# A change to a kernel

A Trainium2 kernel in raw Bass for eight cores. Each change is traced through the code before it is run; then its result is given, and at the end why.

## The inputs

From the reference program:

~~~python
D_MODEL = 1024
BATCH = 8
SEQ = 4096
DEPTH = 1
HEAD_DIM = 128
HEADS_PER_GROUP = 4
DILATED_GROUPS = ((128, 1), (512, 4), (2048, 16))
N_GROUPS = 3
N_ATTN_HEADS = N_GROUPS * HEADS_PER_GROUP
ATTN_WIDTH = N_ATTN_HEADS * HEAD_DIM
ATTN_OUT_WIDTH = HEADS_PER_GROUP * HEAD_DIM
BLOCK = 128
CONV_WIDTH = D_MODEL
CONV_K = 3
D_FF = 4 * D_MODEL
N_MOD = 6
IN_COLS = 3 * ATTN_WIDTH + 3 * CONV_WIDTH + 2 * D_MODEL
EPS = 1e-6
NEG_INF = -1e30
kernel_name = "hybrid_dilated_attn_shortconv_gated_block"
def setup_inputs(seed: int = 0) -> dict:
    key = jax.random.key(seed)
    ks = jax.random.split(key, 16)
    f32 = jnp.float32
    nrm = lambda k, shape, s: jax.random.normal(k, shape, f32) * s
    return {
        "x": jax.random.normal(ks[0], (BATCH, SEQ, D_MODEL), f32),
        "c": jax.random.normal(ks[1], (BATCH, D_MODEL), f32),
        "w_ada": nrm(ks[2], (DEPTH, D_MODEL, N_MOD * D_MODEL), D_MODEL ** -0.5),
        "b_ada": nrm(ks[3], (DEPTH, N_MOD * D_MODEL), 0.01),
        "g_norm_mix": 1.0 + nrm(ks[4], (DEPTH, D_MODEL), 0.02),
        "w_in": nrm(ks[5], (DEPTH, D_MODEL, IN_COLS), D_MODEL ** -0.5),
        "b_gate": nrm(ks[6], (DEPTH, 2 * D_MODEL), 0.01),
        "conv_w": nrm(ks[7], (DEPTH, CONV_K, CONV_WIDTH), CONV_K ** -0.5),
        "w_branch_attn": nrm(ks[8], (DEPTH, ATTN_OUT_WIDTH, D_MODEL), ATTN_OUT_WIDTH ** -0.5),
        "w_branch_conv": nrm(ks[9], (DEPTH, CONV_WIDTH, D_MODEL), CONV_WIDTH ** -0.5),
        "w_out": nrm(ks[10], (DEPTH, D_MODEL, D_MODEL), D_MODEL ** -0.5),
        "g_norm_mlp": 1.0 + nrm(ks[11], (DEPTH, D_MODEL), 0.02),
        "w_mlp_in": nrm(ks[12], (DEPTH, D_MODEL, D_FF), D_MODEL ** -0.5),
        "w_mlp_out": nrm(ks[13], (DEPTH, D_FF, D_MODEL), D_FF ** -0.5),
        "g_norm_final": 1.0 + nrm(ks[14], (D_MODEL,), 0.02),
    }
~~~

## The kernel

This version passes the check below. Parts that the changes do not touch are left out, as marked.

~~~python
import numpy as np
import concourse.bass as bass
import concourse.mybir as mybir
from concourse.alu_op_type import AluOpType as ALU
from concourse.bass_utils import run_bass_kernel_spmd
F32 = mybir.dt.float32
BF16 = mybir.dt.bfloat16
AF = mybir.ActivationFunctionType
D = 1024
S = 4096
NT = S // 128
KC = D // 128
DFF = 4096
IN_COLS = 9728
EPS = 1e-6
DIL = (1, 4, 16)
N_HEADS = 12
HEADS = [(j, g) for j in range(4) for g in range(3)]
NEG = -30000.0
ROWB = 415 * 512
LEAD = 18
PAIRS = ((0, 2), (2, 1), (3, 2), (5, 1), (6, 2), (8, 2), (10, 2), (12, 2), (14, 2))
class Kernel:
    def __init__(self):
        nc = self.nc = bass.Bass('TRN2', target_bir_lowering=False)
        self.big = nc.alloc_sbuf_tensor('big', [128, ROWB // 4], F32)
        self.ps = [nc.alloc_psum_tensor('ps%d' % b, [128, 512], F32) for b in range(8)]
        self.full = [nc.alloc_semaphore('bank%d_full' % b) for b in range(8)]
        self.free = [nc.alloc_semaphore('bank%d_free' % b) for b in range(8)]
        self.count = [0] * 8
        self.slot = {}
        self.turn = 0
        self.names = {}
        self.dram()
        self.sbuf()
    def sem(self, name):
        if name not in self.names:
            self.names[name] = self.nc.alloc_semaphore(name)
        return self.names[name]
    def dram(self):
        nc = self.nc
        io = self.io = {}
        for name, shape in (('x', [S, D]), ('ccol', [128, 8]), ('w_ada', [12, 128, 8, 512]), ('cols', [128, 48]),
# ... lines 44 to 47 left out
            io[name] = nc.dram_tensor(name, list(shape), F32, kind='ExternalInput').ap()
        io['out'] = nc.dram_tensor('out', [S, D], F32, kind='ExternalOutput').ap()
        for name, shape, dt in (('x1s', [S, D], F32), ('gbd', [2, 128, D], F32), ('fd', [16, 128, 32, 256], BF16),
                                ('hTd', [8, 128, 8, 512], BF16), ('h2d', [8, 128, 8, 512], BF16),
                                ('vd', [N_HEADS, 128, 32, 128], BF16), ('od', [4, 128, S], BF16)):
            io[name] = nc.dram_tensor(name, list(shape), dt, kind='Internal').ap()
    def f32(self, kb, n, parts=128):
        o = int(kb * 1024)
        assert o % 64 == 0 and o + 4 * n <= ROWB, (kb, n)
        return self.big[0:parts, o // 4: o // 4 + n]
    def bf16(self, kb, n):
        o = int(kb * 1024)
        assert o % 64 == 0 and o + 2 * n <= ROWB, (kb, n)
        return self.big[:, o // 4: o // 4 + n // 2].bitcast(BF16)
    def psf(self, b):
        return self.ps[b][:, :]
    def psb(self, b):
        return self.ps[b][:, :].bitcast(BF16)
    def sbuf(self):
        f32, bf16 = self.f32, self.bf16
        self.idb = bf16(207, 128)
        self.modc = f32(207.25, 32)
        self.onesb = bf16(0.25, 128)
        self.ones32 = f32(0.5, 128)
        self.bgate = f32(1.125, 16)
# ... lines 73 to 80 left out
        self.fx = [f32(68 + 4 * i, D) for i in range(4)]
        self.fxn = [bf16(84 + 2 * i, D) for i in range(4)]
        self.fjunk = bf16(92, D)
        self.id32 = f32(94, 128)
        self.wst = [f32(k, 8 * 512).rearrange('p (k n) -> p k n', k=8) for k in (100, 116, 180, 140)]
        self.acca = [[f32(k + 2 * e, 512) for e in range(2)] for k in (132, 136, 196, 200)]
        self.wv = [bf16(156 + 8 * i, 8 * 512).rearrange('p (k n) -> p k n', k=8) for i in range(3)]
        self.vst = [bf16(100 + 4 * i, 4 * 4 * 128).rearrange('p (j b e) -> p j b e', j=4, b=4) for i in range(8)]
        self.oTs = bf16(68, S)
        self.acc = f32(100, 2 * S).rearrange('p (c t) -> p c t', c=2)
        self.qT = [bf16(132, S), bf16(156, S)]
        self.kT = [bf16(140, S), bf16(164, S)]
        self.vt = [bf16(k, S).rearrange('p (b e) -> p b e', b=32) for k in (148, 172)]
        self.wq = [bf16(180 + 4 * i, 8 * 256).rearrange('p (k m n) -> p k m n', k=8, m=2) for i in range(2)]
        self.PT = [bf16(188 + i, 512) for i in range(3)]
        self.bias4 = [f32(192 + 2 * i, 512) for i in range(2)]
        self.sbt = [f32(196 + 2 * i, 512) for i in range(3)]
        self.gst = [f32(68 + 2 * i, 512) for i in range(2)]
        self.brow = [f32(72 + 2 * i, 512, 1) for i in range(2)]
        self.adst = [f32(76 + 8 * i, 4 * 512).rearrange('p (k n) -> p k n', k=4) for i in range(2)]
        self.tmpb = [f32(k, 512) for k in (92, 202, 204)]
        self.accb = [f32(94 + 2 * i, 512) for i in range(3)]
        self.wc = [bf16(k, 3 * 8 * 512).rearrange('p (m k n) -> p m k n', m=3, k=8) for k in (76, 4)]
        self.wgt = [[bf16(k, n * 256).rearrange('p (k n) -> p k n', n=256) for k, n in parts]
                    for parts in (((36, 12), (42, 16)), ((132, 12), (138, 16)), ((50, 12), (146, 16)), ((100, 12), (106, 16)))]
        self.wo = bf16(114, 8 * D).rearrange('p (k n) -> p k n', k=8)
        self.hc = [bf16(k, 8 * 512).rearrange('p (k t) -> p k t', k=8) for k in (28, 156)]
        self.yT = bf16(180, 8 * 512).rearrange('p (k t) -> p k t', k=8)
        self.ccs = f32(56, 512)
        self.ub = [f32(58 + 2 * i, 512) for i in range(2)]
        self.z = f32(62, 514)
# ... lines 112 to 135 left out
    def take(self, E, key, b=None):
        if b is None:
            b = self.turn % 8
            self.turn += 1
        n = self.count[b]
        self.count[b] += 1
        self.slot[key] = (b, n)
        if n:
            E.wait_ge(self.free[b], n)
        return b
    def fill(self, E, key):
        b = (0, 1, 7)[self.turn % 3]
        self.turn += 1
        return self.take(E, key, b)
    def wait_full(self, E, key):
        b, n = self.slot[key]
        E.wait_ge(self.full[b], n + 1)
        return b
    def wait_free(self, E, key):
        b, n = self.slot[key]
        E.wait_ge(self.free[b], n + 1)
    def pe(self, E):
        sem, full, psf, psb = self.sem, self.full, self.psf, self.psb
# ... lines 159 to 191 left out
        for gp in range(192):
# ... lines 193 to 242 left out
    def v_units(self, c):
        if c == 8:
            return [(2, 1, r) for r in range(16)]
        units = [(0, 4 * c + i, 0) for i in range(4)] + [(1, c, r) for r in range(4)]
        if 3 <= c <= 6:
            units += [(2, 0, 4 * (c - 3) + i) for i in range(4)]
        return units
    def v_rows(self, g, n, r, k):
        d = DIL[g]
        h, st = divmod(n * 128 * d + r, 2048)
        return self.hT[:, h, k, st:st + 127 * d + 1:d]
    def h_chunk(self, c):
        return self.hT[:, c // 4, :, (c % 4) * 512:(c % 4) * 512 + 512]
    def v_group(self, c, u):
        return (0, 2, 4, 6, 9, 12, 15, 18, 20)[c] + u // 4
    def conv_units(self, gp):
        n, c = LEAD, gp - 192 + LEAD
        return range((c * 24 + n - 1) // n, ((c + 1) * 24 + n - 1) // n) if c >= 0 else ()
    def pe_ada(self, E, q):
        E.wait_ge(self.sem('adB'), 15 * q + 15)
        b = self.fill(E, ('ada', q))
        if q < 4:
            E.wait_ge(self.sem('brow%d' % (q % 2)), 16 * (q // 2 + 1))
            E.matmul(self.psf(b), lhsT=self.ones32, rhs=self.accb[q % 3], start=True, stop=False)
            mm = E.matmul(self.psf(b), lhsT=self.ones32[0:1, 0:128], rhs=self.brow[q % 2], start=False, stop=True)
        else:
            for i in range(4):
                mm = E.matmul(self.psf(b)[:, i:i + 1], lhsT=self.accb[q % 3][:, i * 128:(i + 1) * 128],
                              rhs=self.ones32[:, 0:1], start=True, stop=True)
        mm.then_inc(self.full[b], 1)
    def pe_proj(self, E, hi, n):
        tc, m = divmod(n, 2)
        w = self.wq[hi % 2]
        if n == 0:
            E.wait_ge(self.sem('wq%d' % (hi % 2)), 16 * (hi // 2 + 1))
        b = self.fill(E, ('qk', hi, n))
        for k in range(8):
            mm = E.matmul(self.psf(b), lhsT=w[:, k, m, :], rhs=self.h_chunk(tc)[:, k, :], start=k == 0, stop=k == 7)
        mm.then_inc(self.full[b], 1)
    def pair(self, gp):
        hi, pm = divmod(gp, 16)
        nb = (S // DIL[HEADS[hi][1]]) // 128
        return hi, 2 * pm, 1 if (2 * pm) % nb == 0 else 0
    def v_at(self, hi, qb):
        d = DIL[HEADS[hi][1]]
        r, n = divmod(qb, (S // d) // 128)
        return self.vt[hi % 2][:, n * d + r, :]
    def pe_scores(self, E, gp):
        hi, qb, s0 = self.pair(gp)
        qT, kT = self.qT[hi % 2], self.kT[hi % 2]
        if gp % 16 == 0:
# ... lines 294 to 296 left out
        sc = self.psf(b)
        if not s0:
            E.matmul(sc[:, 0:128], lhsT=kT[:, (qb - 1) * 128:qb * 128], rhs=qT[:, qb * 128:(qb + 1) * 128],
                     start=True, stop=True)
        E.matmul(sc[:, 128:384], lhsT=kT[:, qb * 128:(qb + 1) * 128], rhs=qT[:, qb * 128:(qb + 2) * 128],
                 start=True, stop=True)
        mm = E.matmul(sc[:, 384:512], lhsT=kT[:, (qb + 1) * 128:(qb + 2) * 128],
                      rhs=qT[:, (qb + 1) * 128:(qb + 2) * 128], start=True, stop=True)
        mm.then_inc(self.full[b], 1)
    def pe_pv(self, E, gp):
        hi, qb, s0 = self.pair(gp)
        if gp % 16 == 0:
            E.wait_ge(self.sem('vt%d' % (hi % 2)), 16 * (hi // 2 + 1))
        E.wait_ge(self.sem('pt'), gp + 1)
        b = self.take(E, ('pv', gp), 5 + gp % 2)
        pb = self.psf(b)
        pt = self.PT[gp % 3]
        pt4 = pt.rearrange('p (b t q) -> p b t q', b=2, t=2)
        E.matmul(pb[:, 0:256], lhsT=self.v_at(hi, qb), rhs=pt[:, 128:384], start=True, stop=False)
        if not s0:
            E.matmul(pb[:, 0:128], lhsT=self.v_at(hi, qb - 1), rhs=pt[:, 0:128], start=False, stop=False)
        E.matmul(pb[:, 128:256], lhsT=self.v_at(hi, qb + 1), rhs=pt[:, 384:512], start=False, stop=True)
        if not s0:
            E.matmul(pb[:, 256:512], lhsT=self.onesb, rhs=pt4[:, :, 0, :], start=True, stop=False)
            mm = E.matmul(pb[:, 256:512], lhsT=self.onesb, rhs=pt4[:, :, 1, :], start=False, stop=True)
        else:
            E.matmul(pb[:, 256:512], lhsT=self.onesb, rhs=pt4[:, :, 1, :], start=True, stop=False)
            mm = E.matmul(pb[:, 384:512], lhsT=self.onesb, rhs=pt[:, 256:384], start=False, stop=True)
        mm.then_inc(self.full[b], 1)
    def pe_conv(self, E, t, n, bank):
        c, m = divmod(n, 3)
        if m == 0 and c == 0:
            E.wait_ge(self.sem('hc%d' % (t % 2)), 16 * (t // 2 + 1))
        if t == 0 and m == 0 and c % 4 == 0:
            E.wait_ge(self.sem('wc%d' % (c // 4)), 16)
        b = bank(E, (('cc', 'cx', 'cb')[m], t, c))
        for k in range(8):
            mm = E.matmul(self.psf(b), lhsT=self.wc[c // 4][:, (1, 2, 0)[m], k, (c % 4) * 128:(c % 4) * 128 + 128],
                          rhs=self.hc[t % 2][:, k, :], start=k == 0, stop=k == 7)
        mm.then_inc(self.full[b], 1)
    def pe_gate(self, E, t, f):
        self.pe_sigmoids(E, t, f)
        self.pe_branches(E, t, f)
    def pe_sigmoids(self, E, t, f):
        (wb, wg), c = self.wgt[f // 2], slice(128 * (f % 2), 128 * (f % 2) + 128)
        h = self.hc[t % 2]
        if t == 0 and f % 2 == 0:
            E.wait_ge(self.sem('wg%d' % (f // 2)), 32)
        for m, name in ((0, 'ga'), (8, 'gb')):
            b = self.take(E, (name, t, f))
            for k in range(8):
                mm = E.matmul(self.psf(b), lhsT=wg[:, m + k, c], rhs=h[:, k, :], start=k == 0, stop=k == 7)
            mm.then_inc(self.full[b], 1)
# ... lines 350 to 363 left out
    def pe_out(self, E, t, i):
        if i == 0:
            E.wait_ge(self.sem('mrg'), 8 * (t + 1))
            if t == 0:
                E.wait_ge(self.sem('wo'), 16)
        for half in range(2):
            b = self.take(E, ('o', t, i, half))
            for f in range(8):
                mm = E.matmul(self.psf(b), lhsT=self.mrg[:, f, i * 128:(i + 1) * 128],
                              rhs=self.wo[:, f, half * 512:(half + 1) * 512], start=f == 0, stop=f == 7)
            mm.then_inc(self.full[b], 1)
    def pe_flip(self, E, t):
        E.wait_ge(self.sem('xn2'), 4 * (t + 1))
        for kp in range(4):
            b = self.take(E, ('h2', t, kp))
            for kk in range(2):
                for i in range(4):
                    c0 = kk * 512 + i * 128
                    k = kp * 2 + kk
                    mm = E.transpose(out=self.psb(b)[:, c0:c0 + 128], in_=self.xn[i][:, k * 128:(k + 1) * 128],
                                     identity=self.idb)
            mm.then_inc(self.full[b], 1)
# ... lines 386 to 390 left out
        for name, wi, hi, bank in (('P1', 0, 0, 'a'), ('P6', 4, 4, 'x'), ('P2', 1, 1, 'a'), ('P7', 5, 5, 'x'),
                                   ('P5', 3, 3, 'y'), ('P4', 2, 6, 'x'), ('P3', 6, 2, 'y')):
# ... lines 393 to 429 left out
    def act(self, E):
        sem, free = self.sem, self.free
        E.wait_ge(sem('small'), 80)
        E.activation(out=self.c_sig, in_=self.c_sb, func=AF.Sigmoid).then_inc(sem('csig'), 1)
# ... lines 434 to 449 left out
        for gp in range(192):
# ... lines 451 to 467 left out
            if g == 0 and (hi == 0 or pm >= 8):
                b = self.wait_full(E, ('pv', gp))
                if hi:
                    E.wait_ge(sem('oT'), 8 * j)
# ... lines 472 to 506 left out
    def act_norm(self, E, g):
        E.wait_ge(self.sem('xo_add'), 4 * g + 4)
        for r in range(2):
            q = 2 * g + r
            if q:
                E.wait_ge(self.sem('sq3'), q)
            E.activation(out=self.junk2, in_=self.xo[q % 4], func=AF.Square,
                         accum_out=self.stat[q][:, 0:1]).then_inc(self.sem('sq3'), 1)
        for r in range(2):
            q = 2 * g + r
            E.wait_ge(self.sem('var3'), q + 1)
            E.activation(out=self.stat[q][:, 4:5], in_=self.stat[q][:, 0:1], func=AF.Sqrt).then_inc(self.sem('sd3'), 1)
    def act_row(self, E, i):
        st = self.stat[i]
        E.wait_ge(self.sem('fx%d' % (i % 4)), 16 * (i // 4 + 1))
        E.activation(out=self.fjunk, in_=self.fx[i % 4], func=AF.Square, accum_out=st[:, 0:1]).then_inc(self.sem('sq'), 1)
        E.wait_ge(self.sem('var'), i + 1)
        E.activation(out=st[:, 2:3], in_=st[:, 1:2], func=AF.Sqrt).then_inc(self.sem('sd'), 1)
    def act_hT(self, E, c):
        if c == 0:
            E.wait_ge(self.sem('modc'), 2)
        for kp in range(2):
            b = self.wait_full(E, ('xT', c, kp))
            for kk in range(2):
                k = kp * 2 + kk
                op = E.activation(out=self.h_chunk(c)[:, k, :], in_=self.psb(b)[:, kk * 512:(kk + 1) * 512], func=AF.Identity,
                                  bias=self.modc[:, 8 + k:9 + k], scale=self.modc[:, k:k + 1])
            op.then_inc(self.free[b], 1)
    def act_v(self, E, c, u):
        gi = self.v_group(c, u)
        b = self.wait_full(E, ('v', c, u))
        if gi >= 8:
            E.wait_ge(self.sem('vst%d' % (gi % 8)), 16 * (gi // 8))
        E.activation(out=self.vst[gi % 8][:, :, u % 4, :], in_=self.psf(b).rearrange('p (j e) -> p j e', j=4),
                     func=AF.Copy).then_inc(self.free[b], 1)
    def act_bias(self, E, hi):
        j, g = HEADS[hi]
        if hi >= 2:
            self.wait_free(E, ('sc', (hi - 2) * 16 + 15))
        E.dma_start(out=self.bias4[hi % 2], in_=self.io['abias'][4 * g + j]).then_inc(self.sem('bias%d' % (hi % 2)), 16)
    def qk_view(self, hi, n):
        tc, m = divmod(n, 2)
        d = DIL[HEADS[hi][1]]
        dst = (self.qT, self.kT)[m][hi % 2].rearrange('p (r l) -> p r l', r=d)
        return dst[:, :, tc * (512 // d):(tc + 1) * (512 // d)]
    def act_proj(self, E, hi, n):
        b = self.wait_full(E, ('qk', hi, n))
        if n < 2 and hi == 1:
            self.wait_full(E, ('v', 8, 15))
        if n < 2 and hi >= 2:
            self.wait_full(E, ('sc', (hi - 2) * 16 + 15))
        E.activation(out=self.qk_view(hi, n), in_=self.psf(b).rearrange('p (m r) -> p r m', r=DIL[HEADS[hi][1]]),
                     func=AF.Copy, scale=float(128 ** -0.5) if n % 2 == 0 else 1.0).then_inc(self.free[b], 1)
    def act_exp(self, E, gp):
        hi, qb, s0 = self.pair(gp)
        v = slice(s0 * 128, 512)
        if gp >= 3:
            self.wait_full(E, ('pv', gp - 3))
        self.wait_free(E, ('sc', gp))
        E.activation(out=self.PT[gp % 3][:, v], in_=self.sbt[gp % 3][:, v], func=AF.Exp).then_inc(self.sem('pt'), 1)
    def act_ada(self, E, q):
        b = self.wait_full(E, ('ada', q))
        if q >= 2:
            E.wait_ge(self.sem('gst%d' % (q % 2)), 16)
        E.activation(out=self.gst[q % 2], in_=self.psf(b), func=AF.Copy).then_inc(self.free[b], 1)
    def act_den(self, E, j, s):
        if s == 0:
            self.wait_free(E, ('pv', 48 * j + 46))
            self.wait_free(E, ('pv', 48 * j + 47))
        den = self.acc[:, 1, s * 512:(s + 1) * 512]
        E.activation(out=den, in_=den, func=AF.Ln).then_inc(self.sem('ln'), 1)
        E.wait_ge(self.sem('ln'), 8 * j + s + 1)
        E.activation(out=den, in_=den, func=AF.Exp, scale=-1.0).then_inc(self.sem('rden'), 1)
    def act_conv(self, E, t, n):
# ... lines 581 to 587 left out
        else:
            self.wait_free(E, ('cx',) + divmod(v - 1, 8))
        if t >= 2 and c == 0:
            E.wait_ge(self.sem('h2d'), 16 * (t - 1))
        E.activation(out=self.ccs, in_=self.psf(b), func=AF.Copy).then_inc(self.free[b], 1)
    def act_gate(self, E, t, f):
        v = t * 8 + f
        b = self.wait_full(E, ('ga', t, f))
        if v >= 2:
            E.wait_ge(self.sem('mrg'), v - 1)
        if v == 1:
            E.wait_ge(self.sem('oT'), 32)
        E.activation(out=self.sa[v % 2], in_=self.psf(b), func=AF.Sigmoid,
                     bias=self.bgate[:, f:f + 1]).then_inc(self.free[b], 1)
        b = self.wait_full(E, ('gb', t, f))
        E.activation(out=self.sb[v % 2], in_=self.psf(b), func=AF.Sigmoid,
                     bias=self.bgate[:, 8 + f:9 + f]).then_inc(self.free[b], 1)
    def act_squares(self, E, t):
        sums = self.stat[t]
        if t:
            self.wait_full(E, ('h2', t - 1, 3))
        else:
            E.wait_ge(self.sem('od3b'), 16)
        for i in range(4):
            E.wait_ge(self.sem('x1'), (t * 4 + i) * 2 + 2)
            E.activation(out=self.xn[i], in_=self.xt[i], func=AF.Square,
                         accum_out=sums[:, i:i + 1]).then_inc(self.sem('sq2'), 1)
    def act_sd2(self, E, t):
        sums = self.stat[t]
        E.wait_ge(self.sem('var2'), t + 1)
        E.activation(out=sums[:, 4:8], in_=sums[:, 0:4], func=AF.Sqrt).then_inc(self.sem('sd2'), 1)
    def act_flip(self, E, t):
        if t < 7:
# ... lines 621 to 631 left out
    def act_p1(self, E, n):
        G, i = divmod(n, 8)
        for s in range(2):
            b = self.wait_full(E, ('P1', G, 2 * i + s))
            if n:
                E.wait_ge(self.sem('relu'), 8 * n - 2)
            E.activation(out=self.pv1[s][0], in_=self.psf(b), func=AF.Copy).then_inc(self.free[b], 1)
    def act_mlp_in(self, E, G, i):
# ... lines 640 to 642 left out
        for m, (name, at) in enumerate((('P2', None), ('P5', 2), ('P4', 0), ('P3', 1))):
            if m == 3 and n < 31:
                self.act_p1(E, n + 1)
            for s in range(2):
# ... lines 647 to 650 left out
                elif k >= 2:
                    E.wait_ge(self.sem('sq_f'), 6 * n + (2 * m + s - 3 if m else 0))
                if m == 0:
                    b = self.wait_full(E, (name, G, p))
# ... lines 655 to 659 left out
    def dve(self, E):
        sem, free = self.sem, self.free
        E.wait_ge(sem('small'), 80)
        E.tensor_copy(out=self.idb, in_=self.id32).then_inc(sem('consts'), 1)
        E.memset(self.onesb, 1.0).then_inc(sem('consts'), 1)
        E.memset(self.ones32, 1.0).then_inc(sem('consts'), 1)
        E.wait_ge(sem('csig'), 1)
        E.tensor_tensor(out=self.cact, in0=self.c_sb, in1=self.c_sig, op=ALU.mult).then_inc(sem('cact'), 1)
# ... lines 668 to 674 left out
        ps = self.psf(b)
        E.tensor_tensor(out=self.modc[:, 8:16], in0=ps[:, 0:8], in1=self.cols[:, 16:24], op=ALU.add).then_inc(sem('modc'), 1)
        self.dve_scale(E, self.modc[:, 0:8], ps[:, 8:16], self.cols[:, 24:32], self.cols[:, 0:8], b)
        self.dve_hT(E, 0)
# ... lines 679 to 694 left out
        for gp in range(192):
# ... lines 696 to 712 left out
            elif hi and pm < 8:
                b = self.wait_full(E, ('pv', gp))
                E.wait_ge(sem('oT'), 8 * (j - 1) + pm // 2 + 1)
                E.tensor_copy(out=self.acc[:, :, pm * 256:(pm + 1) * 256],
                              in_=self.psf(b).rearrange('p (c t) -> p c t', c=2)).then_inc(free[b], 1)
# ... lines 718 to 754 left out
    def dve_var(self, E, i):
        st = self.stat[i]
        E.wait_ge(self.sem('sq'), i + 1)
        E.tensor_scalar(out=st[:, 1:2], in0=st[:, 0:1], scalar1=1.0 / D, scalar2=EPS, op0=ALU.mult,
                        op1=ALU.add).then_inc(self.sem('var'), 1)
    def dve_row(self, E, i):
        st = self.stat[i]
        c, r = divmod(i, 4)
        E.wait_ge(self.sem('sd'), i + 1)
        E.reciprocal(out=st[:, 3:4], in_=st[:, 2:3]).then_inc(self.sem('rstd'), 1)
        if c and r < 3:
            E.wait_ge(self.sem('xTd'), 3 * (c - 1) + r + 1)
        if c and r == 3:
            self.wait_full(E, ('xT', c - 1, 3))
        E.wait_ge(self.sem('rstd'), i + 1)
        E.tensor_scalar(out=self.fxn[r], in0=self.fx[r], scalar1=st[:, 3:4], scalar2=None,
                        op0=ALU.mult).then_inc(self.sem('xn'), 1)
    def dve_ada_sums(self, E, cg):
        w = self.wst[cg]
        for k in range(8):
# ... lines 775 to 780 left out
            else:
                E.wait_ge(self.sem('adA'), 8 * cg + k - 1)
                E.scalar_tensor_tensor(out=a, in0=w[:, k, :], scalar=self.cact[:, k:k + 1], in1=a, op0=ALU.mult,
                                       op1=ALU.add).then_inc(self.sem('adA'), 1)
    def dve_scale(self, E, out, ps, bias, gain, b):
        E.scalar_tensor_tensor(out=out, in0=ps, scalar=1.0, in1=bias, op0=ALU.add, op1=ALU.add).then_inc(self.free[b], 1)
        self.wait_free(E, 'modc')
        E.tensor_tensor(out=out, in0=out, in1=gain, op=ALU.mult).then_inc(self.sem('modc'), 1)
    def dve_hT(self, E, c):
        if c == 0:
            E.wait_ge(self.sem('modc'), 2)
        for kp in range(2, 4):
            b = self.wait_full(E, ('xT', c, kp))
            for kk in range(2):
                k = kp * 2 + kk
                op = E.tensor_scalar(out=self.h_chunk(c)[:, k, :], in0=self.psb(b)[:, kk * 512:(kk + 1) * 512],
                                     scalar1=self.modc[:, k:k + 1], scalar2=self.modc[:, 8 + k:9 + k], op0=ALU.mult,
                                     op1=ALU.add)
            op.then_inc(self.free[b], 1)
    def dve_v(self, E, c, u):
        gi = self.v_group(c, u)
        b = self.wait_full(E, ('v', c, u))
        if gi >= 8:
            E.wait_ge(self.sem('vst%d' % (gi % 8)), 16 * (gi // 8))
        E.tensor_copy(out=self.vst[gi % 8][:, :, u % 4, :],
                      in_=self.psf(b).rearrange('p (j e) -> p j e', j=4)).then_inc(self.free[b], 1)
    def dve_proj(self, E, hi, n):
        b = self.wait_full(E, ('qk', hi, n))
        if n < 2 and hi == 1:
            self.wait_full(E, ('v', 8, 15))
        if n < 2 and hi >= 2:
            self.wait_full(E, ('sc', (hi - 2) * 16 + 15))
        E.tensor_copy(out=self.qk_view(hi, n),
                      in_=self.psf(b).rearrange('p (m r) -> p r m', r=DIL[HEADS[hi][1]])).then_inc(self.free[b], 1)
    def dve_ada(self, E, q):
        b = self.wait_full(E, ('ada', q))
        ps = self.psf(b)[:, 0:4]
# ... lines 818 to 827 left out
    def dve_scores(self, E, gp):
        hi, qb, s0 = self.pair(gp)
        v = slice(s0 * 128, 512)
        if gp % 16 == 0:
            E.wait_ge(self.sem('bias%d' % (hi % 2)), 16 * (hi // 2 + 1))
        b = self.wait_full(E, ('sc', gp))
        if gp >= 3:
            E.wait_ge(self.sem('pt'), gp - 2)
        E.tensor_tensor(out=self.sbt[gp % 3][:, v], in0=self.psf(b)[:, v], in1=self.bias4[hi % 2][:, v],
                        op=ALU.add).then_inc(self.free[b], 1)
    def dve_pv(self, E, gp):
        hi, qb, s0 = self.pair(gp)
        d = DIL[HEADS[hi][1]]
        if gp % 16 == 0:
            self.wait_free(E, ('pv', gp - 1))
            self.wait_free(E, ('pv', gp - 2))
            self.wait_free(E, ('pv', gp - 9))
        r, n = divmod(qb, (S // d) // 128)
        st = r + d * 128 * n
        av = self.acc[:, :, st:st + 255 * d + 1:d]
        b = self.wait_full(E, ('pv', gp))
        E.tensor_tensor(out=av, in0=self.psf(b).rearrange('p (c t) -> p c t', c=2), in1=av,
                        op=ALU.add).then_inc(self.free[b], 1)
    def dve_oT(self, E, j, s):
        if s == 0:
            if j:
                E.wait_ge(self.sem('od%d' % (j - 1)), 16)
            else:
                E.wait_ge(self.sem('gst0'), 32)
                E.wait_ge(self.sem('gst1'), 32)
        sl = slice(s * 512, (s + 1) * 512)
        E.wait_ge(self.sem('rden'), 8 * j + s + 1)
        E.tensor_tensor(out=self.oTs[:, sl], in0=self.acc[:, 0, sl], in1=self.acc[:, 1, sl],
                        op=ALU.mult).then_inc(self.sem('oT'), 1)
# ... lines 862 to 864 left out
        sem = self.sem
# ... lines 866 to 883 left out
    def dve_gate(self, E, t, f):
        s = (t * 8 + f) % 2
        b = self.wait_full(E, ('yc', t, f))
        self.wait_free(E, ('gb', t, f))
        E.tensor_tensor(out=self.sb[s], in0=self.psf(b), in1=self.sb[s], op=ALU.mult).then_inc(self.free[b], 1)
        b = self.wait_full(E, ('ya', t, f))
        E.tensor_tensor(out=self.sa[s], in0=self.psf(b), in1=self.sa[s], op=ALU.mult).then_inc(self.free[b], 1)
    def dve_out(self, E, t):
        sem = self.sem
# ... lines 893 to 913 left out
    def dve_norm2(self, E, t):
        sem = self.sem
        sums = self.stat[t]
        E.wait_ge(sem('sq2'), 4 * (t + 1))
        E.tensor_scalar(out=sums[:, 0:4], in0=sums[:, 0:4], scalar1=1.0 / D, scalar2=EPS, op0=ALU.mult,
                        op1=ALU.add).then_inc(sem('var2'), 1)
        E.wait_ge(sem('sd2'), t + 1)
        E.reciprocal(out=sums[:, 8:12], in_=sums[:, 4:8]).then_inc(sem('rstd2'), 1)
        E.wait_ge(sem('rstd2'), t + 1)
        for i in range(4):
            E.tensor_scalar(out=self.xn[i], in0=self.xt[i], scalar1=sums[:, 8 + i:9 + i], scalar2=None,
                            op0=ALU.mult).then_inc(sem('xn2'), 1)
    def dve_h2_sums(self, E, G):
        b11, b21, b22, t1, t2, t3, t4 = self.hs[G % 2]
        E.wait_ge(self.sem('hs%d' % (G % 2)), 64 * (G // 2 + 1))
        E.tensor_tensor(out=t3, in0=b22, in1=t1, op=ALU.subtract).then_inc(self.sem('hT3'), 1)
        E.wait_ge(self.sem('hT3'), G + 1)
        E.tensor_tensor(out=t1, in0=t1, in1=b11, op=ALU.subtract).then_inc(self.sem('hT1'), 1)
        E.wait_ge(self.sem('hT1'), G + 1)
        E.tensor_tensor(out=t2, in0=b22, in1=t1, op=ALU.subtract).then_inc(self.sem('hT2'), 1)
        E.wait_ge(self.sem('hT2'), G + 1)
        E.tensor_tensor(out=t4, in0=b21, in1=t2, op=ALU.subtract).then_inc(self.sem('hT4'), 1)
    def dve_w1(self, E, q):
        a11, a12, a22, s1, s2, s3, s4 = [self.w1t[q][:, i] for i in range(7)]
        done = self.sem('w1s')
        E.wait_ge(self.sem('w1_%d' % q), 16)
        E.tensor_tensor(out=s3, in0=a11, in1=s1, op=ALU.subtract).then_inc(done, 1)
        E.wait_ge(done, 4 * q + 1)
        E.tensor_tensor(out=s1, in0=s1, in1=a22, op=ALU.add).then_inc(done, 1)
        E.wait_ge(done, 4 * q + 2)
        E.tensor_tensor(out=s2, in0=s1, in1=a11, op=ALU.subtract).then_inc(done, 1)
        E.wait_ge(done, 4 * q + 3)
        E.tensor_tensor(out=s4, in0=a12, in1=s2, op=ALU.subtract).then_inc(done, 1)
    def dve_w2(self, E, q):
        b11, b21, t1, b22, t2, t3, t4 = [self.w2t[q][:, :, i, :] for i in range(7)]
        done = self.sem('w2s')
        E.wait_ge(self.sem('w2_%d' % q), 32)
        E.tensor_tensor(out=t3, in0=b22, in1=t1, op=ALU.subtract).then_inc(done, 1)
        E.wait_ge(done, 4 * q + 1)
        E.tensor_tensor(out=t1, in0=t1, in1=b11, op=ALU.subtract).then_inc(done, 1)
        E.wait_ge(done, 4 * q + 2)
        E.tensor_tensor(out=t2, in0=b22, in1=t1, op=ALU.subtract).then_inc(done, 1)
        E.wait_ge(done, 4 * q + 3)
        E.tensor_tensor(out=t4, in0=b21, in1=t2, op=ALU.subtract).then_inc(done, 1)
    def fst_of(self, n):
        return self.fst[2 if n == 1 else n % 2]
    def dve_mlp_in(self, E, G, i):
        n = G * 8 + i
        sem = self.sem
# ... lines 963 to 989 left out
    def dve_f_sums(self, E, g):
        (fl, fh), (s1, s2, s3, s4) = self.fa[g % 2], self.fs
        ta, tb = slice(0, 128), slice(128, 256)
        sem = self.sem
        E.wait_ge(sem('fa%d' % (g % 2)), 32 * (g // 2 + 1))
        if g:
            self.wait_full(E, ('P5', 'o', g - 1))
        else:
            self.wait_full(E, ('P3', 2, 15))
        E.tensor_tensor(out=s1, in0=fl[:, :, tb], in1=fh[:, :, tb], op=ALU.add).then_inc(sem('fs'), 1)
        E.tensor_tensor(out=s3, in0=fl[:, :, ta], in1=fl[:, :, tb], op=ALU.subtract).then_inc(sem('fs'), 1)
        E.wait_ge(sem('fs'), 4 * g + 1)
        E.tensor_tensor(out=s2, in0=s1, in1=fl[:, :, ta], op=ALU.subtract).then_inc(sem('fs'), 1)
    def dve_f_last(self, E, g):
        fh, (s1, s2, s3, s4) = self.fa[g % 2][1], self.fs
        if g:
            self.wait_full(E, ('P3', 'o', g - 1))
        else:
            self.wait_full(E, ('P3', 3, 15))
        E.wait_ge(self.sem('fs'), 4 * g + 3)
        E.tensor_tensor(out=s4, in0=fh[:, :, 0:128], in1=s2, op=ALU.subtract).then_inc(self.sem('fs'), 1)
    def dve_mlp_out(self, E, g):
        sem = self.sem
# ... lines 1013 to 1015 left out
        if g:
            E.wait_ge(sem('xo_add'), 4 * g)
        else:
            E.wait_ge(sem('relu'), 256)
        E.tensor_tensor(out=u2, in0=self.psf(b), in1=p1, op=ALU.add).then_inc(self.free[b], 1)
        if g:
            self.dve_norm(E, g - 1)
        else:
            E.wait_ge(sem('g2b'), 16)
        b = self.wait_full(E, ('P2', 'o', g))
        E.tensor_tensor(out=c1, in0=self.psf(b), in1=self.g2b[:, 0:512], op=ALU.mult).then_inc(self.free[b], 1)
        b = self.wait_full(E, ('P7', 'o', g))
        E.tensor_tensor(out=u3, in0=self.psf(b), in1=p1, op=ALU.add).then_inc(self.free[b], 1)
        b = self.wait_full(E, ('P5', 'o', g))
        self.wait_free(E, ('P7', 'o', g))
        E.tensor_tensor(out=u3, in0=self.psf(b), in1=u3, op=ALU.add).then_inc(self.free[b], 1)
# ... lines 1032 to 1034 left out
        E.tensor_tensor(out=p1, in0=self.psf(b), in1=p1, op=ALU.add).then_inc(self.free[b], 1)
        b = self.wait_full(E, ('P3', 'o', g))
        E.tensor_tensor(out=u2, in0=self.psf(b), in1=u2, op=ALU.add).then_inc(self.free[b], 1)
        if g < 15:
            self.dve_f_last(E, g + 1)
        else:
            self.dve_norm(E, 15)
    def dve_norm(self, E, g):
# ... lines 1043 to 1052 left out
        if g == 0:
            E.wait_ge(sem('gfb'), 16)
        for q in (2 * g, 2 * g + 1):
            x, st = self.xo[q % 4], self.stat[q]
            E.wait_ge(sem('rstd3'), q + 1)
            E.scalar_tensor_tensor(out=x, in0=x, scalar=st[:, 8:9], in1=self.gfb, op0=ALU.mult,
                                   op1=ALU.mult).then_inc(sem('xo_out'), 1)
    def pool(self, E):
        sem, io = self.sem, self.io
        for g in range(3):
            E.wait_ge(sem('wst%d' % (1, 7, 7)[g]), 16)
            E.dma_start(out=self.wv[g], in_=io['wv'][g]).then_inc(sem('wv%d' % g), 16)
        E.wait_ge(sem('adA'), 32)
        self.pool_wq(E, 0)
        self.pool_wq(E, 1)
        for hi in range(12):
            if hi + 2 < 12:
                self.pool_wq(E, hi + 2)
            if hi < 4:
                self.pool_ada(E, 2 * hi)
                self.pool_ada(E, 2 * hi + 1)
            if hi == 6:
                for q in (5, 6, 7):
                    self.wait_free(E, ('ada', q))
                self.pool_wc(E, 0)
            if hi == 10:
                E.wait_ge(sem('hTd'), 128)
                self.wait_full(E, ('qk', 11, 7))
                self.pool_wc(E, 1)
                self.wait_full(E, ('qk', 11, 15))
                self.pool_wg(E, 0)
                self.wait_full(E, ('pv', 175))
                self.pool_wg(E, 1)
                self.pool_wg(E, 2)
            if hi == 11:
                for c in range(8):
                    self.pool_conv(E, 0, c)
        E.wait_ge(sem('oT'), 32)
        self.pool_wg(E, 3)
        E.dma_start(out=self.wo, in_=io['w_out']).then_inc(sem('wo'), 16)
        for f in range(8):
            self.pool_gate(E, 0, f)
        for t in range(1, 8):
            for c in range(8):
                self.pool_conv(E, t, c)
            if t == 7:
                self.wait_full(E, ('cb', 7, 7))
                for q in range(4):
                    self.pool_w1(E, q)
            for f in range(8):
                self.pool_gate(E, t, f)
                if t == 7 and f in (1, 5):
# ... lines 1105 to 1136 left out
            E.tensor_tensor(out=u3, in0=u3, in1=g2[:, hi], op=ALU.mult).then_inc(sem('xo_g2'), 1)
            E.wait_ge(sem('xo_g2'), 3 * g + 1)
            E.tensor_tensor(out=xb[:, hi], in0=xb[:, hi], in1=u3, op=ALU.add).then_inc(sem('xo_add'), 1)
            self.wait_free(E, ('P4', 'o', g))
            E.tensor_tensor(out=p1, in0=p1, in1=g2[:, lo], op=ALU.mult).then_inc(sem('xo_g2'), 1)
            E.wait_ge(sem('xo_g2'), 3 * g + 2)
            E.tensor_tensor(out=xb[:, lo], in0=xb[:, lo], in1=p1, op=ALU.add).then_inc(sem('xo_add'), 1)
            self.wait_free(E, ('P3', 'o', g))
            E.tensor_tensor(out=u2, in0=u2, in1=g2[:, hi], op=ALU.mult).then_inc(sem('xo_g2'), 1)
            E.wait_ge(sem('xo_g2'), 3 * g + 3)
            E.tensor_tensor(out=xa[:, hi], in0=xa[:, hi], in1=u2, op=ALU.add).then_inc(sem('xo_add'), 1)
    def pool_wq(self, E, hi):
        if hi >= 2:
            self.wait_full(E, ('qk', hi - 2, 15))
        E.dma_start(out=self.wq[hi % 2], in_=self.io['wqk'][hi]).then_inc(self.sem('wq%d' % (hi % 2)), 16)
    def pool_ada(self, E, q):
        done = self.sem('adB')
        acc = self.accb[q % 3]
        def product(k):
            if k % 4 == 0:
                E.wait_ge(self.sem('adst%d' % (k // 4)), 16 * (q + 1))
            if k == 0 and q >= 3:
                self.wait_free(E, ('ada', q - 3))
            if k >= 4:
                E.wait_ge(done, 15 * q + 2 * k - 4)
            elif q and k:
                E.wait_ge(done, 15 * q)
            E.tensor_scalar(out=acc if k == 0 else self.tmpb[k % 3], in0=self.adst[k // 4][:, k % 4, :],
                            scalar1=self.cact[:, k:k + 1], scalar2=0.0, op0=ALU.mult, op1=ALU.add).then_inc(done, 1)
        def total(k):
            E.wait_ge(done, 15 * q + 2 * k)
            E.tensor_tensor(out=acc, in0=acc, in1=self.tmpb[k % 3], op=ALU.add).then_inc(done, 1)
        product(0)
        product(1)
        for k in range(2, 8):
            product(k)
            total(k - 1)
        total(7)
    def pool_wc(self, E, h):
        E.dma_start(out=self.wc[h], in_=self.io['wcv'][h]).then_inc(self.sem('wc%d' % h), 16)
    def pool_wg(self, E, q):
        for part, k0, k1 in ((1, 12, 28), (0, 0, 12)):
            E.dma_start(out=self.wgt[q][part], in_=self.io['wg'][q][:, k0:k1, :]).then_inc(self.sem('wg%d' % q), 16)
    def pool_w1(self, E, q):
        p, n, _ = self.wtile[q]
        E.dma_start(out=self.w1t[q][:, 0:4].rearrange('p q k n -> p (q k n)'),
                    in_=self.io['w1'][:, p:p + n].rearrange('p j q k n -> p (j q k n)')).then_inc(self.sem('w1_%d' % q), 16)
    def pool_w2(self, E, q):
        j, n, _ = self.wtile[q]
        for p in range(j, j + n):
            self.wait_full(E, ('P3', 3, p))
        for at in (0, 2):
            E.dma_start(out=self.w2t[q][:, :, at:at + 2, :], in_=self.io['w2'][:, j:j + n, at:at + 2, :]
                        ).then_inc(self.sem('w2_%d' % q), 16)
    def pool_conv(self, E, t, c):
        v = t * 8 + c
        sem = self.sem
        z, u, cr = self.z, self.ub[v % 2], self.carry[c]
        if v == 0:
            self.wait_full(E, ('qk', 11, 15))
        if v:
            E.wait_ge(sem('tap2'), v)
            E.wait_ge(sem('tap0'), v)
        if t >= 2 and c == 0:
            E.wait_ge(sem('h2d'), 16 * (t - 1))
        if t == 0:
            E.memset(z[:, 0:2], 0.0).then_inc(sem('head'), 1)
        else:
            E.wait_ge(sem('carry'), v - 7)
            E.tensor_copy(out=z[:, 0:2], in_=cr).then_inc(sem('head'), 1)
        self.wait_free(E, ('cx', t, c))
        if v >= 2:
            self.wait_free(E, ('cb',) + divmod(v - 2, 8))
        E.wait_ge(sem('head'), v + 1)
        E.tensor_scalar(out=u, in0=z[:, 0:512], scalar1=self.convw[:, c * 3:c * 3 + 1], scalar2=0.0, op0=ALU.mult,
                        op1=ALU.add).then_inc(sem('tap0'), 1)
        E.tensor_copy(out=cr, in_=z[:, 512:514]).then_inc(sem('carry'), 1)
    def pool_gate(self, E, t, f):
        s = (t * 8 + f) % 2
        self.wait_free(E, ('ya', t, f))
        E.tensor_tensor(out=self.mrg[:, f, :], in0=self.sa[s], in1=self.sb[s], op=ALU.add).then_inc(self.sem('mrg'), 1)
    def sp(self, E):
# ... lines 1219 to 1228 left out
        for i in range(4, 8):
            self.sp_row(E, i)
        for c in range(9):
            if c < 6:
                for i in range(4):
                    self.sp_row(E, 4 * (c + 2) + i)
            for q in range(len(self.v_units(c)) // 4):
                self.sp_v(E, c, 4 * q)
        self.sp_vt(E, 0)
        for t in range(8):
            E.dma_start(out=io['hTd'][t], in_=self.h_chunk(t)).then_inc(sem('hTd'), 16)
        for hi in range(12):
            if hi < 11:
                self.sp_vt(E, hi + 1)
            if hi == 0:
                self.sp_brow(E, 0)
                self.sp_brow(E, 1)
            if 1 <= hi <= 2:
                for q in (2 * hi - 2, 2 * hi - 1):
                    self.wait_free(E, ('ada', q))
                    E.dma_start(out=io['gbd'][q // 2][:, (q % 2) * 512:(q % 2) * 512 + 512], in_=self.gst[q % 2]
                                ).then_inc(sem('gst%d' % (q % 2)), 16)
                    if hi == 1:
                        self.sp_brow(E, q + 2)
            if hi < 4:
                for q in (2 * hi, 2 * hi + 1):
                    self.sp_adst(E, q)
            j, g = HEADS[hi]
            if j and g == 0:
                E.wait_ge(sem('oT'), 8 * j)
                E.dma_start(out=io['od'][j - 1], in_=self.oTs).then_inc(sem('od%d' % (j - 1)), 16)
        self.wait_full(E, ('qk', 11, 7))
        E.wait_ge(sem('hTd'), 128)
        self.sp_h(E, 0)
        self.wait_full(E, ('sc', 191))
        self.sp_h(E, 1)
        self.wait_full(E, ('pv', 191))
        E.wait_ge(sem('gst0'), 32)
        E.wait_ge(sem('gst1'), 32)
        E.dma_start(out=self.g1b, in_=io['gbd'][0]).then_inc(sem('g1b'), 16)
        E.wait_ge(sem('oT'), 25)
# ... lines 1270 to 1275 left out
        E.dma_start(out=io['od'][3][:, 512:S], in_=self.oTs[:, 512:S]).then_inc(sem('od3b'), 16)
        E.wait_ge(sem('pt'), 192)
        for t in range(1, 8):
            self.sp_x(E, t - 1)
# ... lines 1280 to 1320 left out
    def sp_row(self, E, i):
        if i >= 4:
            E.wait_ge(self.sem('xn'), i - 3)
        E.dma_start(out=self.fx[i % 4], in_=self.io['x'][i * 128:(i + 1) * 128, :]).then_inc(self.sem('fx%d' % (i % 4)), 16)
    def sp_v(self, E, c, u):
        for i in range(4):
            self.wait_free(E, ('v', c, u + i))
        g, n, r = self.v_units(c)[u]
        gi = self.v_group(c, u)
        b0 = n * DIL[g] + r
        E.dma_start(out=self.io['vd'][4 * g:4 * g + 4, :, b0:b0 + 4, :].rearrange('j p b e -> p j (b e)'),
                    in_=self.vst[gi % 8].rearrange('p j b e -> p j (b e)')).then_inc(self.sem('vst%d' % (gi % 8)), 16)
    def sp_vt(self, E, hi):
        j, g = HEADS[hi]
        if hi < 3:
            for c in range(9):
                for u in range(0, len(self.v_units(c)), 4):
                    if self.v_units(c)[u][0] == g:
                        gi = self.v_group(c, u)
                        E.wait_ge(self.sem('vst%d' % (gi % 8)), 16 * (gi // 8 + 1))
        if hi == 1:
            self.wait_full(E, ('v', 8, 15))
        if hi >= 2:
            self.wait_full(E, ('pv', 16 * hi - 17))
        E.dma_start(out=self.vt[hi % 2], in_=self.io['vd'][4 * g + j]).then_inc(self.sem('vt%d' % (hi % 2)), 16)
    def sp_brow(self, E, q):
        if q >= 2:
            self.wait_full(E, ('ada', q - 2))
        E.dma_start(out=self.brow[q % 2], in_=self.io['brow'][:, q * 512:(q + 1) * 512]).then_inc(self.sem('brow%d' % (q % 2)), 16)
    def sp_adst(self, E, q):
        cg = (4, 5, 10, 11, 6, 7, 8, 9)[q]
        for h in range(2):
            if q:
                E.wait_ge(self.sem('adB'), 15 * q - 15 + (5, 13)[h])
            E.dma_start(out=self.adst[h], in_=self.io['w_ada'][cg][:, 4 * h:4 * h + 4, :]).then_inc(self.sem('adst%d' % h), 16)
    def sp_h(self, E, t):
        if t >= 2:
            self.wait_full(E, ('gb', t - 2, 7))
        E.dma_start(out=self.hc[t % 2], in_=self.io['hTd'][t]).then_inc(self.sem('hc%d' % (t % 2)), 16)
    def sp_oT(self, E, t):
        E.dma_start(out=self.oTc, in_=self.io['od'][:, :, t * 512:(t + 1) * 512].rearrange('j p t -> p j t')
                    ).then_inc(self.sem('oTc'), 16)
    def sp_x(self, E, t):
        for i in range(4):
            if t:
                E.wait_ge(self.sem('x1s%d' % i), 16 * t)
                E.wait_ge(self.sem('xn2'), 4 * (t - 1) + i + 1)
            r = t * 512 + i * 128
            E.dma_start(out=self.xt[i], in_=self.io['x'][r:r + 128, :]).then_inc(self.sem('xt%d' % i), 16)
    def sp_x1(self, E, t):
        for i in range(4):
            r = t * 512 + i * 128
            E.wait_ge(self.sem('x1'), (t * 4 + i) * 2 + 2)
            E.dma_start(out=self.io['x1s'][r:r + 128, :], in_=self.xt[i]).then_inc(self.sem('x1s%d' % i), 16)
    def sp_h2d(self, E, t):
        self.wait_free(E, ('h2', t, 3))
        E.dma_start(out=self.io['h2d'][t], in_=self.h2s).then_inc(self.sem('h2d'), 16)
# ... lines 1378 to 1391 left out
    def sp_fst(self, E, n):
        G, i = divmod(n, 8)
        E.wait_ge(self.sem('sq_f'), 6 * n + 6)
        self.wait_free(E, ('P2', G, 2 * i))
        self.wait_free(E, ('P2', G, 2 * i + 1))
        for s in range(4):
            fhi, thi = s // 2, s % 2
            g0 = G * 4 + thi * 2
            j0 = fhi * 16 + 2 * i
            E.dma_start(out=self.io['fd'][g0:g0 + 2, :, j0:j0 + 2, :].rearrange('g p j t -> p g j t'),
                        in_=self.fst_of(n)[:, s]).then_inc(self.sem('fst%d' % (n % 2)), 16)
    def sp_f(self, E, g):
        if g >= 16:
            return
        if g >= 2:
            self.wait_full(E, ('P3', 'o', g - 2))
# ... lines 1408 to 1415 left out
    def sp_xo(self, E, g):
        if g >= 16:
            return
        if g >= 2:
            E.wait_ge(self.sem('out%d' % (g % 2)), 32 * (g // 2))
        for q in (2 * g, 2 * g + 1):
            E.dma_start(out=self.xo[q % 4], in_=self.io['x1s'][q * 128:(q + 1) * 128, :]
                        ).then_inc(self.sem('xo%d' % (g % 2)), 16)
# ... lines 1424 to 1426 left out
            def _(E):
                self.pe(E)
            @block.scalar
            def _(E):
                self.act(E)
            @block.vector
            def _(E):
                self.dve(E)
            @block.gpsimd
            def _(E):
                self.pool(E)
            @block.sync
            def _(E):
                self.sp(E)
        return self.nc
def build_program():
    return Kernel().build()
# ... lines 1444 to 1504 left out
_CACHE = {}
def kernel(**inputs):
    if 'nc' not in _CACHE:
        _CACHE['nc'] = build_program()
    nc = _CACHE['nc']
    cores = list(range(8))
    in_maps = make_in_maps(inputs, cores)
    res = run_bass_kernel_spmd(nc, in_maps, core_ids=cores)
    return np.stack([np.asarray(r['out'], dtype=np.float32) for r in res.results], axis=0)
~~~

## The check

Each version is built for the chip and then run in the instruction-level simulator with its race detector on. The run must end, and the outputs must be finite and agree with the reference within bounds. A version can fail by a data race, a semaphore race, a deadlock, NaN or inf, wrong values, a read of memory that it has not written, or a refusal by the build. The simulator fills memory that was never written with NaN and refuses most reads of bytes that still belong to an earlier tile.

## Change 1, to the kernel above

~~~diff
--- before.py
+++ after.py
@@ -93,6 +93,7 @@
         self.vt = [bf16(k, S).rearrange('p (b e) -> p b e', b=32) for k in (148, 172)]
         self.wq = [bf16(180 + 4 * i, 8 * 256).rearrange('p (k m n) -> p k m n', k=8, m=2) for i in range(2)]
         self.PT = [bf16(188 + i, 512) for i in range(3)]
+        self.PS = [bf16(k, 256).rearrange('p (b q) -> p b q', b=2) for k in (191, 191.5, 206.5)]
         self.bias4 = [f32(192 + 2 * i, 512) for i in range(2)]
         self.sbt = [f32(196 + 2 * i, 512) for i in range(3)]
         self.gst = [f32(68 + 2 * i, 512) for i in range(2)]
@@ -317,12 +318,14 @@
             E.matmul(pb[:, 0:128], lhsT=self.v_at(hi, qb - 1), rhs=pt[:, 0:128], start=False, stop=False)
         E.matmul(pb[:, 128:256], lhsT=self.v_at(hi, qb + 1), rhs=pt[:, 384:512], start=False, stop=True)
         if not s0:
-            E.matmul(pb[:, 256:512], lhsT=self.onesb, rhs=pt4[:, :, 0, :], start=True, stop=False)
-            mm = E.matmul(pb[:, 256:512], lhsT=self.onesb, rhs=pt4[:, :, 1, :], start=False, stop=True)
+            E.wait_ge(self.sem('ps'), self.sums(gp + 1))
+            mm = E.matmul(pb[:, 256:512], lhsT=self.onesb, rhs=self.PS[gp % 3], start=True, stop=True)
         else:
             E.matmul(pb[:, 256:512], lhsT=self.onesb, rhs=pt4[:, :, 1, :], start=True, stop=False)
             mm = E.matmul(pb[:, 384:512], lhsT=self.onesb, rhs=pt[:, 256:384], start=False, stop=True)
         mm.then_inc(self.full[b], 1)
+    def sums(self, gp):
+        return sum(1 for i in range(gp) if not self.pair(i)[2])
     def pe_conv(self, E, t, n, bank):
         c, m = divmod(n, 3)
         if m == 0 and c == 0:
@@ -1065,28 +1068,35 @@
         E.wait_ge(sem('adA'), 32)
         self.pool_wq(E, 0)
         self.pool_wq(E, 1)
-        for hi in range(12):
-            if hi + 2 < 12:
+        for gp in range(192):
+            hi, pm = divmod(gp, 16)
+            if pm == 0 and hi + 2 < 12:
                 self.pool_wq(E, hi + 2)
-            if hi < 4:
-                self.pool_ada(E, 2 * hi)
-                self.pool_ada(E, 2 * hi + 1)
-            if hi == 6:
+            for i in range(2 * gp, min(2 * gp + 2, 120)):
+                self.pool_ada(E, *divmod(i, 15))
+            if gp == 96:
                 for q in (5, 6, 7):
                     self.wait_free(E, ('ada', q))
                 self.pool_wc(E, 0)
-            if hi == 10:
+            if gp == 167:
                 E.wait_ge(sem('hTd'), 128)
                 self.wait_full(E, ('qk', 11, 7))
                 self.pool_wc(E, 1)
+            if gp == 176:
                 self.wait_full(E, ('qk', 11, 15))
                 self.pool_wg(E, 0)
                 self.wait_full(E, ('pv', 175))
                 self.pool_wg(E, 1)
                 self.pool_wg(E, 2)
-            if hi == 11:
-                for c in range(8):
-                    self.pool_conv(E, 0, c)
+            for n in self.conv_units(gp):
+                if n % 3 == 1:
+                    self.pool_conv(E, 0, n // 3)
+            if not self.pair(gp)[2]:
+                pt4 = self.PT[gp % 3].rearrange('p (b t q) -> p b t q', b=2, t=2)
+                E.wait_ge(sem('pt'), gp + 1)
+                if gp >= 3:
+                    self.wait_full(E, ('pv', gp - 3))
+                E.tensor_tensor(out=self.PS[gp % 3], in0=pt4[:, :, 0, :], in1=pt4[:, :, 1, :], op=ALU.add).then_inc(sem('ps'), 1)
         E.wait_ge(sem('oT'), 32)
         self.pool_wg(E, 3)
         E.dma_start(out=self.wo, in_=io['w_out']).then_inc(sem('wo'), 16)
@@ -1149,10 +1159,11 @@
         if hi >= 2:
             self.wait_full(E, ('qk', hi - 2, 15))
         E.dma_start(out=self.wq[hi % 2], in_=self.io['wqk'][hi]).then_inc(self.sem('wq%d' % (hi % 2)), 16)
-    def pool_ada(self, E, q):
+    def pool_ada(self, E, q, r):
         done = self.sem('adB')
         acc = self.accb[q % 3]
-        def product(k):
+        if r < 2 or (r < 13 and r % 2 == 0):
+            k = r if r < 2 else r // 2 + 1
             if k % 4 == 0:
                 E.wait_ge(self.sem('adst%d' % (k // 4)), 16 * (q + 1))
             if k == 0 and q >= 3:
@@ -1163,15 +1174,10 @@
                 E.wait_ge(done, 15 * q)
             E.tensor_scalar(out=acc if k == 0 else self.tmpb[k % 3], in0=self.adst[k // 4][:, k % 4, :],
                             scalar1=self.cact[:, k:k + 1], scalar2=0.0, op0=ALU.mult, op1=ALU.add).then_inc(done, 1)
-        def total(k):
+        else:
+            k = 7 if r == 14 else (r - 1) // 2
             E.wait_ge(done, 15 * q + 2 * k)
             E.tensor_tensor(out=acc, in0=acc, in1=self.tmpb[k % 3], op=ALU.add).then_inc(done, 1)
-        product(0)
-        product(1)
-        for k in range(2, 8):
-            product(k)
-            total(k - 1)
-        total(7)
     def pool_wc(self, E, h):
         E.dma_start(out=self.wc[h], in_=self.io['wcv'][h]).then_inc(self.sem('wc%d' % h), 16)
     def pool_wg(self, E, q):
~~~

### Trace

1. The diff in order.
 - `sbuf`: adds `self.PS`, three bf16 tiles of 256 columns (512 bytes) at 191, 191.5 and 206.5 KiB.
 - `pe_pv`: for pairs with `s0 == 0`, the two ones-matmuls into `pb[:, 256:512]` become one over `self.PS[gp % 3]`, behind a wait on a new semaphore `ps`. Banks 5 and 6 are touched as before.
 - `sums(gp)`: counts pairs below `gp` with `s0 == 0`.
 - `pool`: the per-head loop becomes a loop over 192 pairs. It issues two `pool_ada` steps per pair up to 120, moved `pool_wc`, `pool_wg` and `pool_conv` calls, and a new add from `PT` into `PS` that increments `ps`.
 - `pool_ada(q, r)`: performs a single step `r` of 15 instead of the whole chunk.

2. Space for `PS`. `PT` is `bf16(188 + i, 512)`, 1024 bytes each, so it ends at 191 KiB, and `bias4` starts at 192. The first two `PS` tiles fill 191 to 192 exactly. The third spans 211456 to 211968 bytes. `tmpb[2]` (204, 2 KiB) ends at 206 KiB and `idb` starts at 207. All three starts are multiples of 64, and the end is under ROWB = 212480. `wst[2]` at 180 to 196 KiB overlaps the first two, but Pool passes `E.wait_ge(sem('adA'), 32)` before the loop, so those sums have finished with it. Some `sbuf` lines are left out, so the emptiness of 206.5 cannot be confirmed.

3. Is the sum the right one? `pt4` splits the 512 columns as (b, t, q). Columns 0:128 are key block qb-1 with query block qb, and 128:256 are key qb with query qb. Columns 256:384 are key qb with query qb+1, and 384:512 are key qb+1 with query qb+1. Adding over t gives the two query blocks, shape [128, 2, 128], matching `PS` and the 256 output columns. For `s0 == 0` the exp writes all 512 columns, so nothing unwritten is read. The operands are SBUF, which GpSimd can access; the Trainium skill bars it only from PSUM.

4. Are the new hazards ordered?
 - RAW on `PT`: Pool waits `pt >= gp + 1`, which ACT increments in pair order.
 - WAR on `PS`: Pool waits `('pv', gp - 3)` full.
 - WAR on `PT`: `act_exp` waits `('pv', gp - 3)` full, and that `pv` itself waited on `ps`, hence on Pool's read. The TensorE page states that matmuls complete in program order, so the increment on the last matmul covers the earlier ones.
 - `ps` has one incrementing engine and rising thresholds.
 These orderings hold, with no data race seen.

5. Is the step map of `pool_ada` faithful? The old order was product 0, product 1, then product k, total k-1 for k = 2 to 7, then total 7: 15 steps. New: r = 0, 1 give products 0, 1; r = 2 gives product `2//2+1` = 2; r = 3 gives total 1; r = 12 gives product 7; r = 13 gives total 6; r = 14 gives total 7. The order is identical, so the wait counts `15 * q + 2 * k - 4` and `15 * q + 2 * k` still match.

6. When do the steps run, and do their inputs arrive in time? Pool at pair gp issues `range(2 * gp, min(2 * gp + 2, 120))` before its `PS` add for that same pair.
 - gp = 0: steps 0 and 1, (q, r) = (0, 0) and (0, 1). They need `adst0 >= 16`, supplied by `sp_adst(0)` at SP's hi = 0. Pair 0 has `s0 == 1`, so there is no add.
 - gp = 7: steps 14 and 15, i.e. (0, 14) and (1, 0). The latter needs `adst0 >= 32`. `sp_adst(1)`, h = 0, waits `adB >= 15 - 15 + 5`... with q = 1 that is 5, already met by then. It flows.
 - gp = 14: steps 28 and 29 finish q = 1.
 - gp = 15: steps 30 and 31, (2, 0) and (2, 1). Step (2, 0) has k = 0 and executes `E.wait_ge(self.sem('adst%d' % (k // 4)), 16 * (q + 1))`, that is `adst0 >= 48`.

7. Who brings `adst0` to 48? Only `sp_adst` increments it among the printed lines, 16 per call. SP's loop calls `sp_adst(0)` and `sp_adst(1)` at hi = 0, giving 32, and `sp_adst(2)` at hi = 1. At hi = 1, SP first runs `self.sp_vt(E, hi + 1)`, i.e. `sp_vt(2)`. There `if hi >= 2: self.wait_full(E, ('pv', 16 * hi - 17))` gives 16·2 − 17 = 15. So the DMA that takes `adst0` to 48 is issued only after `('pv', 15)` is full.

8. What does `('pv', 15)` need now? `pair(15)`: hi = 0, pm = 15, qb = 30. `HEADS[0]` is (0, 0), d = 1, nb = 4096 / 128 = 32, and 30 % 32 is not 0, so `s0 == 0`. The PE executes `E.wait_ge(self.sem('ps'), self.sums(gp + 1))` before the final matmul that carries `then_inc(self.full[b], 1)`. `sums(16)` counts pairs 0 to 15 with `s0 == 0`; only pair 0 has `s0 == 1`, so the threshold is 15. Pool has issued adds for pairs 1 to 14 by then, which is 14. The fifteenth is pair 15's own add.

9. Can Pool reach that add? In Pool's program at gp = 15 the `pool_ada` calls come first, and the wait on `adst0 >= 48` is on the same in-order queue. The GPSIMD queue is described as strict FIFO, so the add cannot pass it. The ring is: Pool at (2, 0) waits for SP's `sp_adst(2)`; SP waits for `('pv', 15)` full; PE waits for `ps >= 15`; Pool's fifteenth `ps` increment stands behind (2, 0). Before the change the PE's `pv` needed nothing from Pool, and that is why the same SP order was harmless.

10. Could the hidden lines open the ring? The left-out SP lines 1219 to 1228 precede the printed row loads, where `adst` at 76 KiB would overlay `fx` at 68 to 84. An extra increment there would also break the count `16 * (q + 1)` that the printed code keeps. The hidden `pe` lines place `pe_ada` and cannot supply `ps` or `adst0`. Nothing printed breaks the ring.

11. Remaining places, briefly. `pool_conv` moved into the loop follows `conv_units`. At gp = 176 Pool waits on `('qk', 11, 15)` and `('pv', 175)`, whose own sum is issued at gp = 175, so that is satisfiable if the projections run by then; the hidden PE schedule decides. These places are past pair 15 and would not be reached.

12. Weighing. The layout, the arithmetic and the buffer hazards of the new add all close. The ring at pair 15 depends on fixed program order and not on timing, so it is met on every schedule and before the later places. The expectation is that the run stops with Pool, SP and PE each waiting on another.

Verdict before the run: it deadlocks (chance of passing: 4 in 100).

### Result

The version deadlocked.

~~~text
DeadlockException: Deadlock detected!
simulate(): machine quiescent with 5 timeline(s) still parked — deadlock:
  Core 0: PE waits for PL, PL waits for SP, SP waits for PE.
  Core 0: PE is stuck at I-1786 (EventSemaphore, just before kernel.py:322): ps (Sem127) is 14 and must be >= 15. PL I-22473 (TensorTensor, kernel.py:1099) would add 1, but comes 6 instructions after I-22467, where PL is stuck; 93 more instructions would add to it.
  Core 0: PL is stuck at I-22467 (EventSemaphore, just before kernel.py:1175): adst0 (Sem239) is 32 and must be >= 48. SP I-24628 (DMACopy, kernel.py:1361) would add 16, but comes 11 instructions after I-24617, where SP is stuck; 5 more instructions would add to it.
  Core 0: SP is stuck at I-24617 (EventSemaphore, just before kernel.py:1351): bank6_full (Sem106) is 31 and must be >= 32. PE I-1787 (Matmult, kernel.py:322) would add 1, but comes 1 instruction after I-1786, where PE is stuck; 225 more instructions would add to it.
  Core 0: ACT is stuck at I-14429 (EventSemaphore, just before kernel.py:475): bank6_full (Sem106) is 31 and must be >= 32. PE I-1787 (Matmult, kernel.py:322) would add 1, but comes 1 instruction after I-1786, where PE is stuck; 225 more instructions would add to it.
  Core 0: DVE is stuck at I-17869 (EventSemaphore, just before kernel.py:839): bank4_full (Sem104) is 30 and must be >= 31. PE I-1791 (Matmult, kernel.py:304) would add 1, but comes 5 instructions after I-1786, where PE is stuck; 195 more instructions would add to it.
~~~

## Trying a fix

Steps 7 to 9 of the trace found it: `ps` 14 of 15, `adst0` 32 of 48 and `bank6_full` 31 of 32 are that ring. Pair 30 repeats it through `sp_vt(3)`, so the patch has SP load each later `adst` pair before the preceding `sp_vt` wait.

~~~diff
--- before.py
+++ after.py
@@ -1257,6 +1257,6 @@
                     if hi == 1:
                         self.sp_brow(E, q + 2)
-            if hi < 4:
-                for q in (2 * hi, 2 * hi + 1):
+            if hi < 3:
+                for q in range(2 * hi + 2 if hi else 0, 2 * hi + 4):
                     self.sp_adst(E, q)
             j, g = HEADS[hi]
~~~

Chunks 2 and 3 are now loaded at hi = 0, 4 and 5 at hi = 1, 6 and 7 at hi = 2. SP's waits of adB 43, 73 and 103 are met at pairs 21, 36 and 51, before `sp_vt` data is needed at pairs 32, 48 and 64. The `ada` frees ahead of chunks 4 and 6 are already needed by Pool. Left-out placements of `pe_ada` and the convolution near pair 174 could still form another ring. Chance of passing: 62 in 100.

The patched version passed the check.

The run confirms that loading the `adst` chunks ahead opens the ring; the patched version was not run on a chip. The patch cures the fault and keeps the whole change. It gives up some early start: `sp_vt(2)`, `sp_vt(3)` and `sp_vt(4)` now stand behind `adB` counts of 43, 73 and 103. The forecast's doubt about left-out `pe_ada` and convolution placements did not come true. No other place needs mending for this ring.

## Why change 1 failed

The rule is program order on in-order queues: a wait cannot be met by an increment that stands behind it in a cycle of such queues. It comes from the order of the code and the message. In the kernel first shown the same `sp_vt` order stood, but `pe_pv` had no `ps` wait, so pair 15 could finish while Pool sat in `pool_ada`. A chip would hang too, since the Trainium skill on debugging hangs lists unsatisfiable semaphore waits as a cause.

The trace in hindsight. The forecast was right. Steps 6 to 9 decided it.

Step 4 is false in "that `pv` itself waited on `ps`": pairs with `s0` = 1, such as pair 0, take the `else` branch and wait on no `ps`. Pool does not read `PT` for them, so the closure stands.

Step 9 is false in "needed nothing from Pool": pair 15 also depended on `pool_wq(0)`, through `wq0` and `pe_proj`. That DMA is issued before the loop, so the ring is unaffected.

Step 10 reasoned from left-out lines; the message confirms it. The doubts of steps 2 and 11, on 206.5 KiB and the later Pool waits, close: the patched version keeps both and passes.

To carry over. When a consumer gains a wait on an engine that also does paced background work, follow each background wait back through the queue that feeds it. Check, at every trip that needs a new load, that this queue is not itself blocked on a result of the consumer that needs an increment standing behind the background wait. A wait on an earlier result is harmless. Here the first two loads came in time and the third did not.
